# FFN second product: which hidden-sum operands are split when produced and which are split on reload

A Trainium2 kernel in Tile, reviewed for correctness before it was run.

## The reference

~~~python
import math
import jax, jax.numpy as jnp
from jax import lax
import numpy as np
D_MODEL = 1024
BATCH = 1
SEQ = 1024
DEPTH = 1
PLE_DIM = 256
D_FF = 2816
EPS = 1e-6
GLA_HEADS = 4
GLA_DK = 128
GLA_DV = 256
GLA_LOWRANK = 16
GLA_TAU = 16.0
GLA_CHUNK = 64
DSA_HEADS = 8
DSA_LATENT = 128
IDX_HEADS = 8
IDX_DIM = 64
TOPK_MAX = 256
Q_BLOCK = 128
REL_BUCKETS = 32
REL_MAX_DIST = 128
IN_SIZES = (
    GLA_HEADS * GLA_DK,
    GLA_HEADS * GLA_DK,
    GLA_HEADS * GLA_DV,
    GLA_HEADS * GLA_DV,
    GLA_LOWRANK,
    DSA_HEADS * DSA_LATENT,
    DSA_LATENT,
    IDX_HEADS * IDX_DIM,
    IDX_DIM,
    IDX_HEADS,
    2 * D_MODEL,
)
D_IN = sum(IN_SIZES)
kernel_name = "gla_dsa_parallel_hybrid_macaron"
def rms_norm(x, g):
    xf = x.astype(jnp.float32)
    y = xf * lax.rsqrt(jnp.mean(xf * xf, axis=-1, keepdims=True) + EPS)
    return (y * g.astype(jnp.float32)).astype(x.dtype)
def swiglu(x, w_in, w_out):
    gate, up = jnp.split(x @ w_in, 2, axis=-1)
    return (jax.nn.silu(gate) * up) @ w_out
def t5_bucket(dist):
    max_exact = REL_BUCKETS // 2
    d = jnp.maximum(dist, 0)
    ratio = jnp.maximum(d, 1).astype(jnp.float32) / max_exact
    large = max_exact + (jnp.log(ratio) / math.log(REL_MAX_DIST / max_exact)
                         * (REL_BUCKETS - max_exact)).astype(jnp.int32)
    large = jnp.minimum(large, REL_BUCKETS - 1)
    return jnp.where(d < max_exact, d, large)
def gla_chunked(q, k, v, log_a):
    B, H, S, dk = q.shape
    dv = v.shape[-1]
    C = GLA_CHUNK
    N = S // C
    def to_chunks(t):
        return jnp.moveaxis(t.reshape(B, H, N, C, t.shape[-1]), 2, 0)
    causal = jnp.tril(jnp.ones((C, C), dtype=bool))[:, :, None]
    def step(state, inp):
        qi, ki, vi, gi = inp
        b = jnp.cumsum(gi.astype(jnp.float32), axis=2)
        o_inter = jnp.einsum('bhtd,bhde->bhte', qi * jnp.exp(b), state)
        diff = b[:, :, :, None, :] - b[:, :, None, :, :]
        decay = jnp.exp(jnp.where(causal, diff, -jnp.inf))
        scores = jnp.einsum('bhtd,bhsd,bhtsd->bhts', qi, ki, decay)
        o_intra = jnp.einsum('bhts,bhse->bhte', scores, vi)
        b_last = b[:, :, -1:, :]
        k_dec = ki * jnp.exp(b_last - b)
        new_state = (jnp.exp(b_last[:, :, 0, :])[..., None] * state
                     + jnp.einsum('bhsd,bhse->bhde', k_dec, vi))
        return new_state, o_inter + o_intra
    state0 = jnp.zeros((B, H, dk, dv), jnp.float32)
    _, out = lax.scan(step, state0, (to_chunks(q), to_chunks(k), to_chunks(v), to_chunks(log_a)))
    return jnp.moveaxis(out, 0, 2).reshape(B, H, S, dv)
def dsa_attention(q, c_kv, q_idx, k_idx, w_idx, rel_bias):
    B, S, H, dc = q.shape
    top_k = min(TOPK_MAX, S // 4)
    nb = S // Q_BLOCK
    key_pos = jnp.arange(S, dtype=jnp.int32)
    bidx = jnp.arange(B)[:, None, None]
    def blocks(t):
        return jnp.moveaxis(t.reshape(B, nb, Q_BLOCK, *t.shape[2:]), 1, 0)
    def one_block(args):
        blk, qb, qib, wb = args
        q_pos = blk * Q_BLOCK + jnp.arange(Q_BLOCK, dtype=jnp.int32)
        dots = jnp.einsum('bthd,bsd->bths', qib, k_idx).astype(jnp.float32) * (IDX_DIM ** -0.5)
        w = wb.astype(jnp.float32) * (IDX_HEADS ** -0.5)
        score = jnp.einsum('bths,bth->bts', jax.nn.relu(dots), w)
        causal = key_pos[None, :] <= q_pos[:, None]
        score = jnp.where(causal[None], score, -jnp.inf)
        _, sel = lax.top_k(score, top_k)
        valid = sel <= q_pos[None, :, None]
        kv_sel = c_kv[bidx, sel]
        bias = rel_bias[t5_bucket(q_pos[None, :, None] - sel)]
        logits = (jnp.einsum('bthc,btkc->bthk', qb, kv_sel).astype(jnp.float32) * (dc ** -0.5)
                  + jnp.moveaxis(bias, -1, 2).astype(jnp.float32))
        logits = jnp.where(valid[:, :, None, :], logits, -jnp.inf)
        probs = jax.nn.softmax(logits, axis=-1)
        return jnp.einsum('bthk,btkc->bthc', probs.astype(kv_sel.dtype), kv_sel)
    out = lax.map(one_block, (jnp.arange(nb, dtype=jnp.int32), blocks(q), blocks(q_idx), blocks(w_idx)))
    return jnp.moveaxis(out, 0, 1).reshape(B, S, H, dc)
def hybrid_mixer(u, w_in, alpha_w, alpha_b, gla_norm_g, gla_w_out, ckv_g, dsa_w_out, rel_bias, w_out):
    B, S, _ = u.shape
    split_pts = np.cumsum(IN_SIZES)[:-1].tolist()
    (gq, gk, gv, gr, ga, dq, dkv, iq, ik, iw, gates) = jnp.split(u @ w_in, split_pts, axis=-1)
    def heads(t, n):
        return t.reshape(B, S, n, -1).transpose(0, 2, 1, 3)
    log_a = jax.nn.log_sigmoid((ga @ alpha_w + alpha_b).astype(jnp.float32)) / GLA_TAU
    o = gla_chunked(heads(gq, GLA_HEADS) * (GLA_DK ** -0.5), heads(gk, GLA_HEADS),
                    heads(gv, GLA_HEADS), heads(log_a, GLA_HEADS))
    o = rms_norm(o, gla_norm_g.reshape(GLA_HEADS, 1, GLA_DV)).astype(u.dtype)
    o = o.transpose(0, 2, 1, 3).reshape(B, S, GLA_HEADS * GLA_DV) * jax.nn.silu(gr)
    y_gla = o @ gla_w_out
    c_kv = rms_norm(dkv, ckv_g)
    od = dsa_attention(dq.reshape(B, S, DSA_HEADS, DSA_LATENT), c_kv,
                       iq.reshape(B, S, IDX_HEADS, IDX_DIM), ik, iw, rel_bias)
    y_dsa = od.reshape(B, S, DSA_HEADS * DSA_LATENT) @ dsa_w_out
    g_gla, g_dsa = jnp.split(jax.nn.sigmoid(gates), 2, axis=-1)
    return (g_gla * y_gla + g_dsa * y_dsa) @ w_out
def setup_inputs(seed: int = 0) -> dict:
    key = jax.random.key(seed)
    ks = jax.random.split(key, 24)
    L, D, F = DEPTH, D_MODEL, D_FF
    def dense(k, shape, fan_in):
        return jax.random.normal(k, shape, jnp.float32) * (fan_in ** -0.5)
    def gain(k, shape):
        return 1.0 + 0.05 * jax.random.normal(k, shape, jnp.float32)
    return {
        "x": jax.random.normal(ks[0], (BATCH, SEQ, D), jnp.float32),
        "p": jax.random.normal(ks[1], (DEPTH, BATCH, SEQ, PLE_DIM), jnp.float32),
        "ffn1_norm": gain(ks[2], (L, D)),
        "ffn1_w_in": dense(ks[3], (L, D, 2 * F), D),
        "ffn1_w_out": dense(ks[4], (L, F, D), F),
        "mix_norm": gain(ks[5], (L, D)),
        "mix_w_in": dense(ks[6], (L, D, D_IN), D),
        "gla_alpha_w": dense(ks[7], (L, GLA_LOWRANK, GLA_HEADS * GLA_DK), GLA_LOWRANK),
        "gla_alpha_b": 0.1 * jax.random.normal(ks[8], (L, GLA_HEADS * GLA_DK), jnp.float32),
        "gla_out_norm": gain(ks[9], (L, GLA_HEADS * GLA_DV)),
        "gla_w_out": dense(ks[10], (L, GLA_HEADS * GLA_DV, D), GLA_HEADS * GLA_DV),
        "ckv_norm": gain(ks[11], (L, DSA_LATENT)),
        "dsa_w_out": dense(ks[12], (L, DSA_HEADS * DSA_LATENT, D), DSA_HEADS * DSA_LATENT),
        "rel_bias": 0.5 * jax.random.normal(ks[13], (REL_BUCKETS, DSA_HEADS), jnp.float32),
        "mix_w_out": dense(ks[14], (L, D, D), D),
        "ffn2_norm": gain(ks[15], (L, D)),
        "ffn2_w_in": dense(ks[16], (L, D, 2 * F), D),
        "ffn2_w_out": dense(ks[17], (L, F, D), F),
        "ple_norm": gain(ks[18], (L, D)),
        "ple_w_gate": dense(ks[19], (L, D, D), D),
        "ple_w_proj": dense(ks[20], (L, PLE_DIM, D), PLE_DIM),
        "final_norm": gain(ks[21], (D,)),
    }
def reference(x, p, ffn1_norm, ffn1_w_in, ffn1_w_out, mix_norm, mix_w_in, gla_alpha_w, gla_alpha_b,
              gla_out_norm, gla_w_out, ckv_norm, dsa_w_out, rel_bias, mix_w_out, ffn2_norm, ffn2_w_in,
              ffn2_w_out, ple_norm, ple_w_gate, ple_w_proj, final_norm):
    h = x
    for i in range(DEPTH):
        h = h + 0.5 * swiglu(rms_norm(h, ffn1_norm[i]), ffn1_w_in[i], ffn1_w_out[i])
        h = h + hybrid_mixer(rms_norm(h, mix_norm[i]), mix_w_in[i], gla_alpha_w[i], gla_alpha_b[i],
                             gla_out_norm[i], gla_w_out[i], ckv_norm[i], dsa_w_out[i], rel_bias,
                             mix_w_out[i])
        h = h + 0.5 * swiglu(rms_norm(h, ffn2_norm[i]), ffn2_w_in[i], ffn2_w_out[i])
        hn = rms_norm(h, ple_norm[i])
        h = h + jax.nn.sigmoid(hn @ ple_w_gate[i]) * (p[i] @ ple_w_proj[i])
    return rms_norm(h, final_norm)
_drawn_inputs = setup_inputs
def setup_inputs(seed=0):
    import zlib
    import numpy as np
    out = dict(_drawn_inputs(seed))
    spreads = {}
    factors = {'gla_alpha_b': 4.714,
     'gla_out_norm': 11.206,
     'ckv_norm': 8.0,
     'ffn2_norm': 3.299,
     'ple_norm': 55.328}
    for name, (base, spread) in spreads.items():
        noise = np.random.default_rng([zlib.crc32(name.encode()), seed]).standard_normal(out[name].shape)
        drawn = base * np.exp(spread * noise) if base else spread * noise
        out[name] = __import__('jax').numpy.asarray(drawn.astype(out[name].dtype))
    for name, factor in factors.items():
        out[name] = (out[name] * factor).astype(out[name].dtype)
    return out
~~~

## The kernel before

This version passed the check below.

Parts that the change does not touch are left out, as marked.

~~~python
import collections
import math
from contextlib import ExitStack
import numpy as np
import concourse.bass as bass
import concourse.tile as tile
from concourse import mybir
F32 = mybir.dt.float32
FR = mybir.dt.float32r
U8 = mybir.dt.uint8
I32 = mybir.dt.int32
AF = mybir.ActivationFunctionType
ALU = mybir.AluOpType
AX = mybir.AxisListType
NOSYNC = mybir.DependencyInfo(mybir.DependencyClass.NoSync, mybir.DependencyReason.DATA)
PSUM = bass.MemoryType.PSUM
DRAM = bass.MemoryType.DRAM
P = 128
T = 1024
KD = 8
NF = 22
KP = KD // 2
FP = NF // 2
WINDOWS = ((0, 4), (4, 8), (8, 11))
ORDER = (0, 1, 2, 3, 4, 5, 6, 7)
AHEAD = 4
EPS = 1e-6
TOPK_PACE = 7.0
LAT_SHARE = 0.99
H = 4
LEVELS = (1, 2, 4, 8, 16, 32, 64)
AH = 8
SCALE = 128.0 ** -0.5
LOW31 = 2 ** 31 - 1
TINY = 2.0 ** -126
SIGNED = 5
TOPK_ROUND = 5.0
FUTURE = -2.0e38
NEG = -1.0e30
SEVEN = (1, 5, 6, 3, 7, 2, 4)
BLOCKS = ((1, 1), (2, 1), (1, 2), (2, 2)), ((1, 1), (1, 2), (2, 1), (2, 2))
BANK = {1: 0, 6: 0, 7: 0, 4: 0, 5: 1, 3: 1, 2: 2}
G1, GM, G2, GP, GF, GO = (8 * i for i in range(6))
GAB, GCK, NG = 48, 52, 53
MISC, IQ, DKV, GQ, GK, GV, DQ, GR, GT = 0, 1, 5, 6, 10, 14, 22, 30, 38
def F(ap):
    return ap.bitcast(F32)
class Layer:
# ... lines 49 to 52 left out
    def pool(self, name, bufs=1, side=None, space=None):
# ... lines 54 to 60 left out
        cm = self.tc.tile_pool(name=name, bufs=bufs, **kw)
        return cm
    def unit(self, pool, tag, name, dtype=F32, bufs=None, shape=(P, T)):
        kw = {} if bufs is None else {"bufs": bufs}
        return pool.tile(list(shape), dtype, tag=tag, name=name, **kw)
# ... lines 66 to 72 left out
    def psum(self, shape, dtype, tag=None, name=None):
        if tag in self.tags:
            return self.pp.tile(shape, dtype, tag=tag, name=name, bufs=self.tags[tag])
# ... lines 76 to 80 left out
        if i < own:
            return self.pg.tile(shape, dtype, tag=tag, name=name, bufs=own)
        return self.pp.tile(shape, dtype, tag=more, name=name, bufs=self.tags[more])
    def raw(self, src, kt, small=None):
        if small is not None:
            raw = small.tile([P, kt * P], F32, tag="m", name="wr")
        else:
            raw = self.wp.tile([P, kt * P], F32, tag="wr", name="wr", bufs=4)
        self.nc.sync.dma_start(raw, src)
        return raw
    def weight(self, src, kt, small=None, ac=None, eng=None, raw=None):
        nc = self.nc
        if raw is None:
            raw = self.raw(src, kt, small)
        if small is not None:
            wh, wl = (small.tile([P, kt * P], FR, tag="m", name=n) for n in ("wh", "wl"))
        else:
            wh, wl = (self.wp.tile([P, kt * P], FR, tag="w", name=n, bufs=5) for n in ("wh", "wl"))
        (ac or nc.scalar).activation(wh, raw, AF.Copy)
        (eng or self.weng).tensor_tensor(wl, raw, F(wh), op=ALU.subtract)
        return wh, wl
    def dense(self, src, kt, xs, w=None, halves=(0, 1), te=None, mid=None, order=None):
        te = te or self.nc.tensor
        wh, wl = w or self.weight(src, kt)
        ps = {h: self.psum([P, 512], F32, tag="d", name="pd") for h in halves}
        for i, k in enumerate(order or range(kt)):
            self.column(te, ps, (wh, wl), k, xs[k], i == 0, i == kt - 1)
            if mid is not None and i == kt - 3:
                next(mid, None)
        return [(slice(h * 512, h * 512 + 512), ps[h]) for h in halves]
    def column(self, te, ps, w, k, x, first, last):
        (wh, wl), (xh, xl) = w, x
        ks = slice(k * P, (k + 1) * P)
        for ww, moving in ((wh, (xh, xl)), (wl, (xh,))):
            for h in ps:
                for v in moving:
                    te.matmul(ps[h], ww[:, ks], v[:, h * 512:h * 512 + 512],
                              start=first and ww is wh and v is xh, stop=last and ww is wl)
    def split(self, src, pool, tag, gain=None, ac=None, eng=None):
        ac, eng = ac or self.nc.scalar, eng or self.nc.vector
        xh = pool.tile([P, T], FR, tag=tag, name="xh")
        xl = pool.tile([P, T], FR, tag=tag, name="xl")
        if gain is None:
            ac.activation(xh, src, AF.Copy)
            eng.tensor_tensor(xl, src, F(xh), op=ALU.subtract)
        else:
            g = self.gains[:, gain:gain + 1]
            ac.activation(xh, src, AF.Copy, scale=g)
            eng.scalar_tensor_tensor(xl, src, g, F(xh), op0=ALU.mult, op1=ALU.subtract)
        return xh, xl
    def rfactor(self, ss, n, out, direct=True, c0=0, c1=8):
        for _ in self.rsteps(ss, n, out, self.nc.tensor, direct, c0, c1):
            pass
    def rsteps(self, ss, n, out, te, direct=True, c0=0, c1=8):
        nc = self.nc
        nb = c1 - c0
        r = self.rp.tile([P, 8], F32, tag="r8", name="r8", bufs=2)[:, :nb]
        pt = self.psum([P, 512], F32, tag="s", name="pstat")
        for c in range(nb):
            te.matmul(pt[:, c:c + 1], ss[:, (c0 + c) * P:(c0 + c + 1) * P], self.ones[:, 0:1], start=True, stop=True)
        nc.vector.tensor_scalar(r, pt[:, :nb], 1.0 / n, EPS, op0=ALU.mult, op1=ALU.add)
        nc.gpsimd.tensor_tensor(r, r, self.mhalf[:, :nb], op=ALU.pow)
        if direct:
            dg = ss[:, c0 * P:c1 * P]
            nc.vector.tensor_tensor(dg.rearrange("p (c t) -> p c t", c=nb),
                                    self.ident[:, None, :].broadcast_to([P, nb, P]),
                                    r[:, :, None].broadcast_to([P, nb, P]), op=ALU.mult)
            yield
            for a in range(0, nb * P, 512):
                ps = self.psum([P, 512], F32, tag="s", name="pr")
                te.matmul(ps, self.ones, dg[:, a:a + 512], start=True, stop=True)
                nc.scalar.activation(out[:, c0 * P + a:c0 * P + a + 512], ps, AF.Copy)
            return
        pt = self.psum([P, 512], F32, tag="s", name="pr")
        te.transpose(pt[:nb, :P], r, self.ident)
        rt = self.rp.tile([P, P], F32, tag="rt", name="rt", bufs=1)
        nc.vector.tensor_copy(rt[:nb, :], pt[:nb, :P])
        row = self.dr.tile([nb, P], F32, name="d_r")
        nc.sync.dma_start(row, rt[:nb, :])
        w = row[:, :]
        nc.sync.dma_start(out[:, c0 * P:c1 * P], bass.AP(w.tensor, w.offset, [[0, P], [1, nb * P]]))
    def products(self, a, w, plain):
        jobs = [_Job(a[w + "i"][f], KP, f < plain) for f in range(NF)]
        for wi, (k0, k1) in enumerate(WINDOWS):
            jobs += [_Job(a[f"{w}o{wi}"][n], k1 - k0) for n in range(KP)]
        return jobs
    def start(self, jobs, between=None):
        self.jobs, self.plain = jobs, sum(j.plain for j in jobs)
        self.loaded, self.ready, self.todo = 0, [], collections.defaultdict(list)
        self.next = (0, 0)
        self.load7(between)
    def load7(self, between=None):
        if self.loaded < len(self.jobs):
            j = self.jobs[self.loaded]
            self.loaded += 1
            for r, row in ((1, (1, 1)), (0, (2, 1))) if between else ((0, (2, 1)), (1, (1, 1))):
                t = self.wp.tile([P, 1024], F32, tag="wr", name="wr", bufs=4)
                self.nc.sync.dma_start(t[:, :2 * j.n], j.src[r])
                for c in range(2):
                    j.blk[row[0], c + 1] = t[:, c * j.n:(c + 1) * j.n]
                if between:
                    between.pop(0)()
            j.w = {1: j.blk[1, 1], 2: j.blk[1, 2], 4: j.blk[2, 2], 7: j.blk[2, 1]}
    def sums7(self, job, step, eng=None):
        if job >= len(self.jobs):
            return
        j = self.jobs[job]
        p, x, y, op = (
            (5, (2, 1), (2, 2), ALU.add), (6, 5, (1, 1), ALU.subtract),
            (3, (1, 2), 6, ALU.subtract), (7, (1, 1), (2, 1), ALU.subtract))[step]
        x, y = (j.blk[v] if isinstance(v, tuple) else j.w[v] for v in (x, y))
        if p != 7:
            j.w[p] = self.wsp.tile([P, 512], F32, tag="ws", name="ws")[:, :j.n]
        (eng or self.pl).tensor_tensor(j.w[p], x, y, op=op)
    def headrest(self, src, n):
        w = self.wp.tile([P, 2, 512], FR, tag="w", name="w", bufs=5)
        self.ac.activation(w[:, 0, :n], src, AF.Copy)
        self.ve.tensor_tensor(w[:, 1, :n], src, F(w[:, 0, :n]), op=ALU.subtract)
        return w
    def split7(self):
        job, q = self.next
        if job < len(self.jobs):
            j = self.jobs[job]
            self.ready.append(self.headrest(j.blk[BLOCKS[job][q]] if j.plain else j.w[SEVEN[q]], j.n))
            self.next = (job, q + 1) if q < (3 if j.plain else 6) else (job + 1, 0)
    def seven(self, job):
        j, ps = self.jobs[job], {}
        for q, p in enumerate(SEVEN):
            at = BANK[p]
            new = at not in ps
            if new:
                ps[at] = self.psum([P, 512], F32, tag="d", name="pd")
            w = self.ready.pop(0)
            for i in range(j.n // P):
                x = j.ops[p][i]
                for ww, half in ((0, 0), (0, 1), (1, 0)):
                    self.te.matmul(ps[at], w[:, ww, i * P:(i + 1) * P], x[:, half * 512:half * 512 + 512],
                                   start=new and i == 0 and ww == 0 and half == 0,
                                   stop=(i + 1) * P == j.n and ww == 1, skip_group_check=True)
            j.done(p, ps[at])
            self.split7()
            step = q - 3 if job == self.plain else q
            if 0 <= step < 4:
                self.sums7(job + 1, step, self.ve if job in self.crowded else None)
            if step == 3:
                self.load7()
            for f in self.todo.pop((job, q), []):
                f()
            yield q
    def later(self, job, q, f):
        self.todo[job + q // 7, q % 7].append(f)
    def head(self, src, pool, tag, gain=None):
        o = pool.tile([P, T], FR, tag=tag, name="xo")
        if gain is None:
            self.ac.activation(o[:, :512], src, AF.Copy)
        else:
            self.ac.activation(o[:, :512], src, AF.Copy, scale=gain)
        return o
    def rest(self, o, src, gain=None):
        if gain is None:
            self.ve.tensor_tensor(o[:, 512:], src, F(o[:, :512]), op=ALU.subtract)
        else:
            self.ve.scalar_tensor_tensor(o[:, 512:], src, gain, F(o[:, :512]), op0=ALU.mult, op1=ALU.subtract)
    def part(self, src, pool, tag):
        o = self.head(src, pool, tag)
        self.rest(o, src)
        return o
    def ffn(self, x, square, R, rs, gain2, d, keep, pool, hp, xa, follow, beside=None):
        nc = self.nc
        plain = self.plain
        lo, hi = slice(0, 512), slice(512, 1024)
        self.crowded = [NF + w * KP - i for w in range(len(WINDOWS)) for i in (1, 0)]
        place = x.place
        def m(name="m"):
            return pool.tile([P, 512], F32, tag="m", name=name)
        if plain:
            self.split7()
            x.tile(0)
            self.split7()
            x.tile(1)
            self.split7()
            self.split7()
            for j in range(2, KD):
                x.tile(j)
            for j in range(KD):
                square(j, x.hs[j])
                if j == KD - 3:
                    self.split7()
            self.split7()
            self.load7()
            x.sums(5)
            x.scaled()
            x.bare(6)
            self.split7()
            self.split7()
            self.load7()
            for i in range(3):
                self.sums7(plain, i, self.ve)
            x.bare(7)
            x.bare(4)
        ops = [{p: [None] * (k1 - k0) for p in SEVEN} for k0, k1 in WINDOWS]
        H = [None] * KD
        hid, ts, sp = d["hid"], d["ts"], d["sp"]
        def apart(p, j):
            return p in (5, 6) and j < FP - 1
        def source(p, j):
            t, h = {1: (hid[2 * j], lo), 2: (hid[2 * j + 1], lo), 3: (hid[2 * j + 1], hi), 5: (ts[2 * j], lo),
                    4: (ts[2 * j], hi), 6: (ts[2 * j + 1], lo), 7: (ts[2 * j + 1], hi)}[p]
            return t[:, h]
        def dues(wi):
            k0, k1 = WINDOWS[wi]
            split = [not apart(p, j) for p in SEVEN for j in range(k0, k1)]
            n = sum(split)
            return [sum(sum(split[:c + 1]) <= min(n, -(-n * t // 12)) for c in range(len(split))) for t in range(14)]
        def feed(wi):
            k0, k1 = WINDOWS[wi]
            todo = [(p, i) for p in SEVEN for i in range(k1 - k0)]
            n, asked = len(todo), []
            def ask():
                while todo and sum(t is not None for t, _, _ in asked) < 6:
                    p, i = todo.pop(0)
                    t = None
                    if not apart(p, k0 + i):
                        t = m("b")
                        nc.sync.dma_start(t, source(p, k0 + i))
                    asked.append((t, p, i))
            ask()
            yield 0
            for c in range(n):
                ask()
                t, p, i = asked.pop(0)
                if t is None:
                    pl, tag = place(p)
                    ops[wi][p][i] = o = pl.tile([P, T], FR, tag=tag, name="xo")
                    nc.sync.dma_start(F(o), sp[2 * (k0 + i) + p - 5])
                else:
                    ops[wi][p][i] = self.part(t, *place(p))
                yield c + 1
        def bring(n):
            for j in (2 * n, 2 * n + 1):
                H[j] = hp.tile([P, T], F32, tag="h", name="hr")
                nc.sync.dma_start(H[j], (keep or self.a["xT"])[j])
        us = {}
        def sums(f, at=0):
            b1, b2 = us.pop(f - 1), us.pop(f)
            def store(p, src):
                if apart(p, f // 2):
                    xh, xl = (pool.tile([P, 512], FR, tag="m", name="m") for _ in range(2))
                    self.ac.activation(xh, src, AF.Copy)
                    self.ve.tensor_tensor(xl, src, F(xh), op=ALU.subtract)
                    for h, t in ((lo, xh), (hi, xl)):
                        nc.sync.dma_start(sp[2 * (f // 2) + p - 5][:, h], F(t))
            ta, tb = (hp.tile([P, T], F32, tag="h", name="ts") for _ in range(2))
            self.later(f + 1, at + 2, lambda: (
                self.ve.tensor_tensor(ta[:, lo], b1[:, hi], b1[:, lo], op=ALU.subtract),
                self.pl.tensor_tensor(tb[:, hi], b2[:, hi], b1[:, hi], op=ALU.subtract)))
            part = hi if apart(5, f // 2) else slice(0, T)
            self.later(f + 1, at + 3, lambda: store(5, ta[:, lo]))
            self.later(f + 1, at + 4, lambda: self.ve.tensor_tensor(tb[:, lo], b2[:, hi], ta[:, lo], op=ALU.subtract))
            self.later(f + 1, at + 5, lambda: (
                self.pl.tensor_tensor(ta[:, hi], b2[:, lo], tb[:, lo], op=ALU.subtract), store(6, tb[:, lo]),
                nc.sync.dma_start(ts[f - 1][:, part], ta[:, part]), nc.sync.dma_start(ts[f][:, part], tb[:, part])))
        def hidden(f):
            g = pool.tile([P, T], F32, tag="t", name="g")
            if f == 0:
                us[f] = pool.tile([P, T], F32, tag="t", name="u")
            tt = self.ve.tensor_tensor
            def times_r(t, h):
                (self.ve if f in self.crowded else self.pl).tensor_tensor(t, t, R[:, h], op=ALU.mult)
            def final(A):
                u = us[f]
                self.ve.scalar_tensor_tensor(u[:, lo], A, 0.5, g[:, lo], op0=ALU.mult, op1=ALU.mult)
                nc.sync.dma_start(hid[f], u)
                if f % 2:
                    sums(f)
            def done(p, ps):
                if p == 5 and f:
                    us[f] = hp.tile([P, T], F32, tag="h", name="u")
                u = us.get(f)
                if p in (1, 5, 6):
                    t, h = {1: (g, lo), 5: (u, hi), 6: (g, hi)}[p]
                    self.ac.activation(t[:, h], ps, AF.Copy)
                elif p == 7:
                    tt(u[:, hi], u[:, hi], ps, op=ALU.add)
                    self.ac.activation(g[:, hi], g[:, hi], AF.Silu)
                    times_r(g[:, hi], hi)
                elif p == 4:
                    self.ve.scalar_tensor_tensor(u[:, hi], u[:, hi], 0.5, g[:, hi], op0=ALU.mult, op1=ALU.mult)
                    self.ac.activation(g[:, lo], g[:, lo], AF.Silu)
                    times_r(g[:, lo], lo)
                    self.later(f + 1, 1, lambda: final(ps))
                else:
                    h = lo if p == 2 else hi
                    tt(g[:, h], g[:, h], ps, op=ALU.add)
                    tt(g[:, h], g[:, h], R[:, h], op=ALU.mult)
            def first(p, ps):
                if p == 3:
                    held.append(ps)
                    return
                if p == 7:
                    next(rs, None)
                    done(3, held.pop())
                done(p, ps)
            held = []
            return done if f or plain else first
        def added(n, begin):
            def done(p, ps):
                i, h = {1: (0, lo), 5: (1, hi), 6: (0, hi), 3: (0, hi), 7: (1, hi), 2: (0, lo), 4: (1, lo)}[p]
                if begin and p == 1:
                    for x in (2 * n, 2 * n + 1):
                        H[x] = hp.tile([P, T], F32, tag="h", name="hr")
                t = H[2 * n + i][:, h]
                if begin and p in (1, 5, 6, 4):
                    self.ac.activation(t, ps, AF.Copy)
                else:
                    self.ve.tensor_tensor(t, t, ps, op=ALU.add)
            return done
        def late(x, h):
            t = m()
            nc.sync.dma_start(t, (keep or self.a["xT"])[x][:, h])
            self.later(NF + 2, 2 * x + (h is hi), lambda: self.ve.tensor_tensor(H[x][:, h], H[x][:, h], t, op=ALU.add))
        for f in range(plain, NF):
            self.jobs[f].ops = x.xs
        for wi in range(len(WINDOWS)):
            for n in range(KP):
                j = self.jobs[NF + wi * KP + n]
                j.ops, j.done = ops[wi], added(n, wi == 0 and n == 0)
        pps, ws = [], []
        def matmuls(f, kp, i, a, h, first, last):
            w, o, ps = ws[f][a + 1, i + 1], x.alone[2 * kp + i, h], pps[f][a, h]
            ks = slice(kp * P, (kp + 1) * P)
            for ww, v in ((0, 0), (0, 512), (1, 0)):
                self.te.matmul(ps, w[:, ww, ks], o[:, v:v + 512], start=first and ww == 0 and v == 0,
                               stop=last and ww == 1)
        def evacuate(f):
            g = pool.tile([P, T], F32, tag="t", name="g")
            u = us[f] = (pool.tile([P, T], F32, tag="t", name="u") if f + 1 < plain else
                         hp.tile([P, T], F32, tag="h", name="u"))
            for a, t in enumerate((g, u)):
                for h in (lo, hi):
                    self.ve.tensor_tensor(t[:, h], pps[f][a, h.start], R[:, h], op=ALU.mult)
            self.ac.activation(g, g, AF.Silu)
            self.ve.scalar_tensor_tensor(u, u, 0.5, g, op0=ALU.mult, op1=ALU.mult)
            nc.sync.dma_start(hid[f], u)
            if f % 2:
                sums(f, 3)
        if plain:
            pps.append({(a, h): self.psum([P, 512], F32, tag="d", name="pd") for a in range(2) for h in (0, 512)})
            ws.append({b: self.ready.pop(0) for b in BLOCKS[0]})
            for kp in range(KP):
                for a, i in ((a, i) for a in range(2) for i in range(2)) if kp == KP - 1 else \
                        ((a, i) for i in range(2) for a in range(2)):
                    for h in (0, 512):
                        matmuls(0, kp, i, a, h, kp == 0 and i == 0, kp == KP - 1 and i == 1)
            pps.append({})
            ws.append({b: self.ready.pop(0) for b in BLOCKS[1]})
            for a, h in ((0, 0), (0, 512), (1, 0), (1, 512)):
                if (a, h) == (1, 0):
                    next(rs, None)
                elif (a, h) == (0, 512):
                    next(rs)
                    x.heads(6)
                    x.rests(6)
                elif (a, h) == (1, 512):
                    evacuate(0)
                pps[1][a, h] = self.psum([P, 512], F32, tag="d", name="pd")
                for kp in range(KP):
                    for i in range(2):
                        matmuls(1, kp, i, a, h, kp == 0 and i == 0, kp == KP - 1 and i == 1)
            for _ in range(3):
                self.split7()
            self.sums7(plain, 3, self.ve)
            self.split7()
            self.later(plain, 0, lambda: (x.heads(7), x.rests(7)))
            self.later(plain, 1, lambda: (x.heads(4), x.rests(4, (0, 1))))
            self.later(plain, 2, lambda: (x.rests(4, (2, 3))))
            self.later(plain, 4, lambda: evacuate(1))
        else:
            end = KD - 1
            self.later(0, 0, lambda: (x.tile(end, (0,)), x.bare(7, (KP - 1,))))
            self.later(0, 1, lambda: (x.heads(7), x.rests(7), x.tile(end, (1,))))
            self.later(0, 2, lambda: (next(rs), x.bare(4, (KP - 1,)), x.heads(4)))
            self.later(0, 3, lambda: x.rests(4))
        feeds, made, turn = None, 0, 0
        follow, raws, xn = list(follow), [], None
        for job in range(plain, len(self.jobs)):
            if job < NF:
                self.jobs[job].done = hidden(job)
            out = job - NF
            last = job == len(self.jobs) - 1
            if out + 1 in (0, KP, 2 * KP):
                wi = (out + 1) // KP
                made, turn = 0, 0
                total, freed = 7 * (WINDOWS[wi][1] - WINDOWS[wi][0]), self.jobs[job].n // P
                due = dues(wi)
            if out == 2 * KP:
                square, Rn, rsn = self.squares(pool)
                xn = [None] * KD
            def take(*js):
                for j in js:
                    xn[j] = self.split(H[j], xa, "x", gain2 + j, self.ac, self.ve)
            for q in self.seven(job):
                if feeds is not None and out + 1 not in (-1, KP - 1, 2 * KP - 1):
                    turn += 1
                    while made < min(total, due[turn], freed * turn):
                        made = next(feeds)
                    if made == total:
                        feeds = None
                if out + 2 in (0, KP, 2 * KP) and q == 5:
                    feeds = feed((out + 2) // KP)
                    next(feeds)
                if 0 <= out < KP - 1 and q == 2:
                    bring(out + 1)
                if out == 1 and q in (3, 5):
                    for h in (lo, hi):
                        late(q // 4, h)
                if out > 2 * KP and q in (2, 4):
                    j = 2 * (out - 2 * KP - 1) + (q == 4)
                    square(j, H[j])
                    if j < 2:
                        take(j)
                if last:
                    if q < len(follow):
                        raws.append(self.raw(follow[q], KD))
                    if q in (4, 6) and raws:
                        self.first.append(self.weight(None, KD, ac=self.ac, eng=self.ve, raw=raws.pop(0)))
                    take(*{0: (2,), 3: (3, 4), 5: (5,), 6: (6, 7)}.get(q, ()))
                    if q == 2 and beside is not None:
                        beside()
        for j in (KD - 2, KD - 1):
            square(j, H[j])
        return H, xn, Rn, rsn
    def squares(self, tpool):
        ss = self.unit(self.rp, "ss", "ss", bufs=1)
        R = self.unit(self.rp, "R", "R", bufs=1)
# ... lines 516 to 523 left out
    def run(self):
# ... lines 525 to 532 left out
        for nm, n in (("h", 8), ("q", 4), ("k", 4), ("v", 8), ("sgr", 8), ("dq", 8), ("gate", 16),
                      ("og", 16), ("od", 16), ("hid", NF), ("h2", KD)):
            d[nm] = [dr.tile([P, T], F32, name=f"d_{nm}{i}") for i in range(n)]
        d["sp"] = [dr.tile([P, T], F32, name=f"d_sp{i}") for i in range(2 * (FP - 1))]
        d["ts"] = [dr.tile([P, T], F32, name=f"d_ts{i}") for i in range(NF)]
        d["dkv"] = dr.tile([P, T], F32, name="d_dkv")
        d["bias"] = dr.tile([P, AH, 256], F32, name="d_bias")
        d["rel"] = dr.tile([AH, 384], F32, name="d_rel")
# ... lines 541 to 548 left out
        self.gains = cp.tile([P, NG], F32, name="gains")
# ... lines 550 to 560 left out
        self.ident = cp.tile([P, P], F32, name="ident")
        nc.sync.dma_start(self.ident, a["consts"][:, 0:128])
        self.ones = cp.tile([P, P], F32, name="ones")
        nc.vector.memset(self.ones, 1.0)
        self.mhalf = cp.tile([P, 16], F32, name="mhalf")
# ... lines 566 to 690 left out
    def mixer_in(self, xs, R, d, mk, mv):
# ... lines 692 to 694 left out
        cm = mk.tile([P, P], F32, name="cm")
        nc.sync.dma_start(cm, a["consts"][:, 256:384])
        self.m1 = mk.tile([P, 256], F32, name="m1")
# ... lines 698 to 708 left out
        self.misc = misc = mi.tile([P, T], F32, name="misc")
        for hs, pm in first[0]:
            nc.vector.tensor_tensor(misc[:, hs], pm, R[:, hs], op=ALU.mult)
        zero = mv.tile([P, T], F32, tag="ev", name="zero", bufs=2)
        nc.vector.memset(zero, 0.0)
        kst = mx.tile([P, T], FR, name="kst")
        kz0 = mx.tile([P, T], FR, name="kz0")
        kz1 = mx.tile([P, T], FR, name="kz1")
        klo = mx.tile([P, T], FR, tag="rl", name="klo", bufs=2)
# ... lines 718 to 725 left out
        iw = mx.tile([P, 8, 8], F32, name="iw")
        sc = [None, None] + [mk.tile([P, (b + 1) * P], F32, name=f"sc{b}") for b in range(2, 8)]
        self.sc = sc
        def index_query(n):
            q = mv.tile([P, T], F32, tag="ev", name="iq", bufs=2)
            for hs, pq in proj(IQ + n) if n else first[1]:
                nc.vector.tensor_tensor(q[:, hs], pq, R[:, hs], op=ALU.mult)
            qh = [mx.tile([P, T], FR, tag="qh", name="qh", bufs=4) for _ in range(2)]
            ql = mx.tile([P, T], FR, tag="ql", name="ql", bufs=2)
# ... lines 735 to 741 left out
        def index_score(n, qh, ql):
            for b in range(2, 8):
                nk = (b + 1) * P
                bs = slice(b * P, (b + 1) * P)
                for i in range(2):
# ... lines 747 to 755 left out
                    r = mx.tile([P, T], F32, tag="rl", name="relu", bufs=2)
# ... lines 757 to 774 left out
        dkv = mv.tile([P, T], F32, tag="ev", name="dkv", bufs=2)
# ... lines 776 to 790 left out
        for t, _ in enumerate(self.project(todo, xs, R, mv)):
            while spent < TOPK_PACE * (t + 1):
# ... lines 793 to 795 left out
                spent += got
            if t < 24 and t % 6 == 5:
                while next(gla):
                    pass
# ... lines 800 to 802 left out
    def topk(self, sc, cm, mv):
# ... lines 804 to 806 left out
        def small(name, dtype=F32):
            return mv.tile([P, 6], dtype, name=f"k_{name}")
# ... lines 809 to 811 left out
        junk = [mv.tile([P, T], U8, name=f"k_junk{i}") for i in range(2)]
# ... lines 813 to 871 left out
        for b in bl:
            n, c = (b + 1) * P, slice(b - 2, b - 1)
            le = junk[:, :n]
            eq, cum = (mv.tile([P, T], F32, tag="ev", name=nm, bufs=2)[:, :n] for nm in ("eq", "cum"))
# ... lines 876 to 883 left out
    def project(self, todo, xs, R, mv):
        nc = self.nc
        for w, dst, kind in todo:
            z = mv.tile([P, T], F32, tag="ev", name="z", bufs=2)
            for hs, pz in self.dense(self.a["wm"][w], KD, xs):
                if kind == "q":
                    nc.vector.scalar_tensor_tensor(z[:, hs], pz, SCALE, R[:, hs], op0=ALU.mult, op1=ALU.mult)
                else:
                    nc.vector.tensor_tensor(z[:, hs], pz, R[:, hs], op=ALU.mult)
            if kind is not None and kind != "q":
                nc.scalar.activation(z, z, kind)
            nc.sync.dma_start(dst, z)
            yield 10.4
    def gla(self, d, gp):
        nc, a = self.nc, self.a
        c8 = "p (c t) -> p c t"
        lm = gp.tile([P, len(LEVELS), 64], U8, name="lm")
        lf = gp.tile([P, len(LEVELS) * 64], F32, tag="A", name="lf", bufs=1)
        nc.sync.dma_start(lf, a["consts"][:, 1024:])
        nc.vector.tensor_copy(lm, lf.rearrange("p (l t) -> p l t", t=64))
        aw = gp.tile([P, H * P], F32, name="aw")
        nc.sync.dma_start(aw, a["alpha_w"])
        BUFS = {"e": 3, "X": 2, "o": 2}
        def u(tag, shape=(P, T), dtype=F32):
            return gp.tile(list(shape), dtype, tag=tag, name=f"g_{tag}", bufs=BUFS.get(tag, 1))
# ... lines 909 to 911 left out
        for h in range(H):
# ... lines 913 to 930 left out
            V = u("V", shape=(P, 8, 256))
# ... lines 932 to 939 left out
            A = u("A", shape=(P, 8, P))
# ... lines 941 to 946 left out
            for li, m in enumerate(LEVELS):
                nn = T // (2 * m)
                v3 = lambda t: t.rearrange("p (n j) -> p n j", j=2 * m)
                E, X = u("e"), u("X")
# ... lines 951 to 969 left out
            dec = gp.tile([P, 8], F32, tag="dec", name="dec", bufs=2)
# ... lines 971 to 985 left out
            S = u("S", shape=(P, 8, 256))
# ... lines 987 to 1030 left out
    def latent(self, d, mk, at):
        nc, a = self.nc, self.a
        BUFS = {"l": 5, "pt": 4, "q": 4, "ct": 2}
        def u(tag, shape=(P, T), dtype=F32):
            return at.tile(list(shape), dtype, tag=tag, name=f"a_{tag}", bufs=BUFS.get(tag, 1))
# ... lines 1036 to 1039 left out
        J = u("l")[:, :P]
# ... lines 1041 to 1046 left out
        X = u("pt", shape=(P, 4, 256))
# ... lines 1048 to 1067 left out
        ckh = at.tile([P, 8, P], FR, name="ckh")
        ckl = at.tile([P, 8, P], FR, name="ckl")
# ... lines 1070 to 1078 left out
        for pair in range(AH // 2):
            qs = []
            bias = at.tile([P, 2, 256], F32, tag="bias", name="bias", bufs=2)
# ... lines 1082 to 1086 left out
            for b in range(8):
# ... lines 1088 to 1091 left out
                for i in range(2):
# ... lines 1093 to 1102 left out
                    nm = at.tile([P, 256], F32, tag="nm", name="nm", bufs=4)
# ... lines 1104 to 1107 left out
                    st = at.tile([P, 6], F32, tag="st", name="st", bufs=4)
# ... lines 1109 to 1150 left out
                oh = at.tile([P, 256], FR, tag="oh", name="oh", bufs=2)
                ol = at.tile([P, 256], FR, tag="ol", name="ol", bufs=2)
# ... lines 1153 to 1159 left out
    def reload(self, src, pool):
        nc = self.nc
        xs = []
        for j in range(KD):
            xh = pool.tile([P, T], FR, tag="x", name="xh")
            xl = pool.tile([P, T], FR, tag="x", name="xl")
# ... lines 1166 to 1169 left out
    def mixer_out(self, d, mg, xp, yp, hp, x, square, begin):
# ... lines 1171 to 1173 left out
        for n in range(KD):
            g = mg.tile([P, T], F32, tag="t", name="g")
            nc.sync.dma_start(g, d["gate"][n])
            y = hp.tile([P, T], F32, tag="h", name=f"y{n}")
# ... lines 1178 to 1181 left out
        for n in range(KD):
            g = mg.tile([P, T], F32, tag="t", name="g")
# ... lines 1184 to 1190 left out
        for n in range(KD):
# ... lines 1192 to 1195 left out
            h = hs[n] = hp.tile([P, T], F32, tag="h", name=f"hm{n}")
# ... lines 1197 to 1208 left out
            x.tile(n)
# ... lines 1210 to 1216 left out
class _InOrder:
    def __init__(self, tc, eng):
        self.tc, self.eng, self.last = tc, eng, None
    def __getattr__(self, name):
        def call(*args, **kw):
            ins = getattr(self.eng, name)(*args, **kw)
            if self.last is not None:
                self.tc.add_manual_dep(ins.ins, self.last, NOSYNC, reason="program order")
# ... lines 1225 to 1230 left out
class _Halves:
    def __init__(self, pool):
        self.pool, self.half = pool, None
    def tile(self, shape, dtype, tag, name):
        if self.half is None:
            t = self.pool.tile([P, T], dtype, tag="t", name=name)
# ... lines 1237 to 1284 left out
class _Tagged:
    def __init__(self, pool, bufs):
        self.p, self.b = pool, bufs
    def tile(self, shape, dtype, tag=None, name=None, bufs=None):
        return self.p.tile(shape, dtype, tag=tag, name=name, bufs=bufs or self.b.get(tag, 1))
# ... lines 1290 to 1319 left out
def arrays_of(i):
# ... lines 1321 to 1323 left out
    for l in (1, 2):
        a[f"w{l}i"] = _blocks(i[f"ffn{l}_w_in"][0], KP, NF, "far")
        for wi, (k0, k1) in enumerate(WINDOWS):
            a[f"w{l}o{wi}"] = _blocks(i[f"ffn{l}_w_out"][0][k0 * 2 * P:k1 * 2 * P], k1 - k0, KP, "near")
    sizes = (512, 512, 1024, 1024, 16, 1024, 128, 512, 64, 8, 2048)
# ... lines 1329 to 1348 left out
def kernel(**inputs):
# ... lines 1350 to 1353 left out
    aps = {n: nc.dram_tensor(n, v.shape, mybir.dt.from_np(v.dtype), kind="ExternalInput").ap()
           for n, v in arrays.items()}
    aps["out"] = nc.dram_tensor("out", (KD, P, T), F32, kind="ExternalOutput").ap()
# ... lines 1357 to 1362 left out
~~~

## The change

Seven products per block pair feed the FFN output projection. Operands 5 and 6, the sums of hidden blocks, were split into high and low parts when produced and kept in the `sp` DRAM tiles for every pair except the last. The change keeps that for operand 5. For operand 6 it starts only at the second window, so the first window's operand 6 is reloaded in fp32 from `ts` and split by `part` just before use. This moves ScalarE, VectorE and DMA work away from the early hidden jobs, and the pacing in `dues` and `feed` follows because both consult `apart`.

~~~diff
--- before.py
+++ after.py
@@ -281,9 +281,9 @@
         ops = [{p: [None] * (k1 - k0) for p in SEVEN} for k0, k1 in WINDOWS]
         H = [None] * KD
         hid, ts, sp = d["hid"], d["ts"], d["sp"]
         def apart(p, j):
-            return p in (5, 6) and j < FP - 1
+            return p == 5 and j < FP - 1 or p == 6 and WINDOWS[0][1] <= j < FP - 1
         def source(p, j):
             t, h = {1: (hid[2 * j], lo), 2: (hid[2 * j + 1], lo), 3: (hid[2 * j + 1], hi), 5: (ts[2 * j], lo),
                     4: (ts[2 * j], hi), 6: (ts[2 * j + 1], lo), 7: (ts[2 * j + 1], hi)}[p]
             return t[:, h]
~~~

## The check

The check is the build for the chip, then a run in the instruction-level simulator with its race detector on. The run must end, and the outputs must be finite and agree with the reference within bounds. The ways it can end:

A. it passes
B. a data race: two accesses to the same memory (SBUF, PSUM or DRAM) that nothing orders, a PSUM bank conflict among them
C. a semaphore race: a wait that different increments can meet, or an increment or clear that is not ordered with a wait and can change what the wait sees
D. deadlock or hang: instructions wait on each other for ever, whether the build finds the cycle, the simulator stops, or the run times out
E. NaN or inf turns up in an output or on the way
F. wrong values: finite, but they differ from the reference by more than the check allows
G. a read of memory that was never written or still holds another tile's data, or an access out of bounds
H. the build refuses the kernel: no space, an operand or instruction that the hardware rules do not allow, or a check of the builder such as low-precision accumulation
I. the chip stops the program with an error

## The review, before the run

`FP` is 11 and `WINDOWS[0][1]` is 4. Precedence groups the new predicate as (p is 5 and j < 10) or (p is 6 and 4 <= j < 10). Its value therefore changes only for p = 6, j = 0..3. Every consumer of `apart` needs checking for those four pairs.

**Readers in `feed(0)`.** With `apart(6, j)` false, `ask` allocates `m("b")` and runs `nc.sync.dma_start(t, source(p, k0 + i))`. `source(6, j)` is `(ts[2 * j + 1], lo)`, so the reads are `ts[1]`, `ts[3]`, `ts[5]` and `ts[7]`, columns 0..511.

**Writers in `sums(f)`, f = 1, 3, 5, 7.** `store(6, tb[:, lo])` now does nothing, because it is guarded by `if apart(p, f // 2)`. The only other store of `tb` is `nc.sync.dma_start(ts[f][:, part], tb[:, part])`. There, `part = hi if apart(5, f // 2) else slice(0, T)`.

That selector still asks about operand 5, and `apart(5, 0..3)` is true, so `part` is `hi`. Columns 0..511 of `ts[1]`, `ts[3]`, `ts[5]` and `ts[7]` are never stored. The value exists in SBUF as `tb[:, lo]` and is dropped.

Before the change, 5 and 6 were always apart together, so one selector served both `ta` and `tb`. Now `ta` needs `hi` while `tb` needs the whole row for j < 4. No other store to `d["ts"]` is visible, each tile has its own name, and the second FFN runs the same `sums`. An earlier call therefore does not fill the half either.

**Consequence.** The initial `ask` at job 20, q = 5 takes four p = 1 loads, passes four apart p = 5 entries and issues p = 6 for i = 0 and 1. Those loads bring never-written DRAM, which the simulator holds as NaN.

`self.part(t, *place(p))` copies it through ScalarE and subtracts it on VectorE. At job 22, q = 2 the matmuls put NaN into bank 0, shared by products 1, 6, 7 and 4. `added` spreads it to H, and the norms spread it to the output.

**Ordering.** The `hi` stores of `ts[1..7]` are issued by job 8, long before job 20. Tile tracks them, but the `lo` read has no producer to wait for. This is missing data, not a race.

**Pacing.** `dues(0)` has n = 24 instead of 20. The due counts for t = 1..12 are 2, 8, 10, 12, 14, 16, 18, 20, 22, 24, 26, 28, within `freed * turn` = 4 × turn.
- At job 22, p = 3 needs 16 made and has 24 at turn 10.
- p = 7 needs 20 and has 26.
- p = 2 needs 24 and has 28.
- p = 4 needs 28 and has 28.

No operand is still `None`, and `due` (14 entries) is not overrun.

**Slots.** At most six "b" tiles are outstanding, as before. `store` takes fewer "m" tiles for f < 8. The `late` tiles come at job 23, after this feed ends. A deadlock looks unlikely.

**Later windows.** For j = 4..9 both operands are apart: `sp` is written and read at the same index, `2 * j + p - 5`. For j = 10 neither is apart and `part` is the whole row. Both are safe.

**Unused tiles.** `sp[1]`, `sp[3]`, `sp[5]` and `sp[7]` are now neither written nor read, which is only wasted DRAM.

**PSUM and numerics.** Matmul flags, banks and evacuations are unchanged. Splitting after an fp32 round trip would give the same high and low parts, if the data had been stored.

The least trusted line is `part = hi if apart(5, f // 2) else slice(0, T)`, used for `tb`. The remaining doubt is whether the tool names an unwritten read or the NaN it yields. Because this unwritten F32 DRAM is NaN-filled rather than refused, NaN is more likely.

Chances: A 2%, B 1%, C 1%, D 3%, E 54%, F 4%, G 32%, H 2%, I 1%.

Forecast: E.

## The result

The version produced NaN or inf.

~~~text
NonfiniteError: d_ts1_202 has 65536 nan elements, 100%
~~~

## The repair

A later version passed the same check. Against the failing version:

~~~diff
--- before.py
+++ after.py
@@ -328,19 +328,19 @@
                     xh, xl = (pool.tile([P, 512], FR, tag="m", name="m") for _ in range(2))
                     self.ac.activation(xh, src, AF.Copy)
                     self.ve.tensor_tensor(xl, src, F(xh), op=ALU.subtract)
                     for h, t in ((lo, xh), (hi, xl)):
                         nc.sync.dma_start(sp[2 * (f // 2) + p - 5][:, h], F(t))
             ta, tb = (hp.tile([P, T], F32, tag="h", name="ts") for _ in range(2))
             self.later(f + 1, at + 2, lambda: (
                 self.ve.tensor_tensor(ta[:, lo], b1[:, hi], b1[:, lo], op=ALU.subtract),
                 self.pl.tensor_tensor(tb[:, hi], b2[:, hi], b1[:, hi], op=ALU.subtract)))
-            part = hi if apart(5, f // 2) else slice(0, T)
+            part = hi if apart(6, f // 2) else slice(0, T)
             self.later(f + 1, at + 3, lambda: store(5, ta[:, lo]))
             self.later(f + 1, at + 4, lambda: self.ve.tensor_tensor(tb[:, lo], b2[:, hi], ta[:, lo], op=ALU.subtract))
             self.later(f + 1, at + 5, lambda: (
                 self.pl.tensor_tensor(ta[:, hi], b2[:, lo], tb[:, lo], op=ALU.subtract), store(6, tb[:, lo]),
                 nc.sync.dma_start(ts[f - 1][:, part], ta[:, part]), nc.sync.dma_start(ts[f][:, part], tb[:, part])))
         def hidden(f):
             g = pool.tile([P, T], F32, tag="t", name="g")
             if f == 0:
                 us[f] = pool.tile([P, T], F32, tag="t", name="u")
~~~

## Why

The changed predicate is `return p == 5 and j < FP - 1 or p == 6 and WINDOWS[0][1] <= j < FP - 1`. With `FP` equal to 11 and `WINDOWS[0][1]` equal to 4, its value differs from the old one only for p = 6 and j = 0..3. For those four pairs operand 6 is no longer kept in `sp`.

The reader follows the new predicate. In `feed`, an operand that is not apart is loaded by `nc.sync.dma_start(t, source(p, k0 + i))`. For p = 6, `source` gives `(ts[2 * j + 1], lo)`, so columns 0..511 of `ts[1]`, `ts[3]`, `ts[5]` and `ts[7]` are now read.

The writer does not follow it. In `sums(f)`, the call `store(6, tb[:, lo])` does nothing for these pairs, because its body stands under `if apart(p, f // 2):`. The remaining store is `nc.sync.dma_start(ts[f][:, part], tb[:, part])`. Its range comes from `part = hi if apart(5, f // 2) else slice(0, T)`, which asks about operand 5 although `tb` carries operand 6. Operand 5 is still apart for j = 0..3, so `part` is `hi`, and the low half of `tb` reaches no DRAM tile. The old predicate gave 5 and 6 the same answer for every j, so one selector was enough for both tiles.

The message fits this arithmetic. A `ts` tile holds 128 × 1024 = 131072 elements, and half of it is 128 × 512 = 65536. "65536 nan elements, 100%" is therefore what a half-row access with no valid element in it would show. In `feed(0)` the first `ask` loads four operands of p = 1, passes four of p = 5 without a load, and then loads p = 6 for i = 0, whose source is `ts[1]`. The tool names `d_ts1_202`, the first unwritten half in that order.

The repair changes one line, to `part = hi if apart(6, f // 2) else slice(0, T)`.
- For j = 0..3 the whole rows of `ta` and `tb` are stored, so `ts[1]`, `ts[3]`, `ts[5]` and `ts[7]` have their low halves before `feed` reads them.
- For j = 4..9 both operands are apart. The range stays `hi`, and the low halves travel through `sp`.
- For j = 10 neither is apart and the whole row is stored, as before.

This is a cure: the missing data is now written, and the repaired version passed the same check, which includes agreement with the reference. The repair has no unrelated lines. It does store the low halves of `ts[0]`, `ts[2]`, `ts[4]` and `ts[6]` needlessly, since operand 5 of those pairs is still read from `sp`. A separate selector for each tile would avoid those stores; that is not run.

The message names no instruction and no FFN call, and it does not explain the suffix 202. That the load in `feed` raised it is inferred from the element count and the tile name.

## On a chip

Yes. The printed code does not store those low halves, so a chip would load whatever bytes that DRAM held and feed them to the product matmuls. The results would be wrong unless those bytes happened to match, and nothing in the printed code would detect it. This rests on the code alone; the NaN fill belongs to the simulator, and what the DRAM would hold on a chip is not shown.

## The review in hindsight

The review forecast E and named the line that the repair changed. The deciding step was listing every consumer of `apart` and noticing that one selector, "`part = hi if apart(5, f // 2) else slice(0, T)`", sets the range for both `ta` and `tb`, while the change had made operands 5 and 6 answer differently for j = 0..3.

It also counted the first `ask` through to p = 6, i = 0, which leads to `ts[1]`, the tile the tool named. Its reason for ranking E above G, that this unwritten F32 DRAM is NaN-filled rather than refused, held.

Its account of the NaN travelling through `part`, the matmuls and `added` to the output was not reached as a report: the tool named the DRAM tile itself. That changes neither the cause nor the letter.

## What to carry to other kernels

When a predicate chooses between two storage paths, list every place that calls it and check that the producer and the consumer of each buffer ask about the same operand. A selector shared by two buffers must cover what the readers of each buffer need, so a change that separates the answers must revisit it; the repaired selector is still shared, and covers both by storing more of `ta` than is read. Comparing the element count in a NaN report with the tile's shape can suggest how large a slice is involved: here 65536 is exactly half of a [128, 1024] tile, and which half, and why, has to come from the code.
